# A change to a kernel

A Trainium2 kernel in raw Bass. Each change is traced through the code before it is run; then its result is given, and at the end why.

## The inputs

From the reference program:

~~~python
D_MODEL = 1024
BATCH = 1
SEQ = 1024
DEPTH = 1
DEC_BATCH = 8
DEC_SEQ = 4
PAST_LEN = 2048
PAGE_SIZE = 128
M_HEADS = 4
M_HEAD_DIM = D_MODEL // 8
D_A = M_HEADS * M_HEAD_DIM
CONV_W = 4
M_CHUNK = 128
N_HEADS = 8
HEAD_DIM = D_MODEL // 16
D_B = N_HEADS * HEAD_DIM
KV_GROUPS = 2
HEADS_PER_GROUP = N_HEADS // KV_GROUPS
KV_W = KV_GROUPS * HEAD_DIM
CMP_STRIDE = 16
CMP_BLOCK = 2 * CMP_STRIDE
SLC_BLOCK = 64
N_SELECT = 16
WINDOW = 512
Q_BLOCK = 128
D_FF = -(-8 * D_MODEL // (3 * 256)) * 256
RMS_EPS = 1e-6
NEG = -1e30
BIG = 1e30
SIZES = (2 * D_A, D_A, D_A, M_HEADS, M_HEADS, D_B, KV_W, KV_W, KV_W, KV_W, KV_W, KV_W, 3 * N_HEADS, 2 * D_MODEL)
SPLITS = tuple(int(s) for s in np.cumsum(SIZES)[:-1])
D_IN = sum(SIZES)
kernel_name = "hybrid_mlstm_nsa_decoder_step"
~~~

The reference program's inputs, by name, type and shape:

~~~text
x_prompt: float32 [1, 1024, 1024]
x_sample: float32 [8, 4, 1024]
cache_k_cmp: float32 [1, 160, 128, 2, 64]
cache_v_cmp: float32 [1, 160, 128, 2, 64]
cache_k_slc: float32 [1, 160, 128, 2, 64]
cache_v_slc: float32 [1, 160, 128, 2, 64]
state_k_win: float32 [1, 8, 512, 2, 64]
state_v_win: float32 [1, 8, 512, 2, 64]
state_conv: float32 [1, 8, 3, 1024]
state_C: float32 [1, 8, 4, 128, 128]
state_n: float32 [1, 8, 4, 128]
state_m: float32 [1, 8, 4]
page_table: int32 [8, 16]
norm_mix: float32 [1, 1024]
w_in: float32 [1, 1024, 5408]
b_in: float32 [1, 5408]
conv_w: float32 [1, 4, 1024]
conv_b: float32 [1, 1024]
cmp_pos_k: float32 [1, 32, 64]
cmp_pos_v: float32 [1, 32, 64]
cmp_proj_k: float32 [1, 64, 64]
cmp_proj_v: float32 [1, 64, 64]
m_norm: float32 [1, 512]
w_a: float32 [1, 512, 1024]
w_b: float32 [1, 512, 1024]
w_o: float32 [1, 1024, 1024]
norm_ffn: float32 [1, 1024]
w_ffn_in: float32 [1, 1024, 5632]
w_ffn_out: float32 [1, 2816, 1024]
norm_final: float32 [1024]
~~~

## The kernel

This version passes the check below. Parts that the changes do not touch are left out, as marked.

~~~python
import math
from contextlib import ExitStack
import numpy as np
import concourse.bass as bass
from concourse import mybir
F32 = mybir.dt.float32
I32 = mybir.dt.int32
F32R = mybir.dt.float32r
U32 = mybir.dt.uint32
ALU = mybir.AluOpType
ACT = mybir.ActivationFunctionType
AX = mybir.AxisListType
P = 128
DM = 1024
KD = DM // P
SEQ = 1024
NB, NT = 8, 4
NS_TOK = NB * NT
TOK = SEQ + NS_TOK
QT = SEQ // P
TT = QT + 1
PAST, PAGE = 2048, 128
MH, MD = 4, 128
DA = MH * MD
CW = 4
NH, HD, NG = 8, 64, 2
HG = NH // NG
GD = NG * HD
STRIDE, CBLK = 16, 32
NSUB = PAST // STRIDE
SBLK, NSEL = 64, 16
NBLK = PAST // SBLK + 1
WIN = 512
DFF = 2816
FT = DFF // P
# ... lines 36 to 43 left out
C_AQ, C_KV, C_G, C_MRG = 2056, 2568, 3336, 3360
# ... lines 45 to 47 left out
FFN_RAW = 3
XT = CH // 4
TOKEN_CHUNKS = [(0, 512), (512, 512), (1024, NS_TOK)]
class Chain:
    def __init__(self, eng, sem, start=0):
        self.eng, self.sem, self.n = eng, sem, start
# ... lines 54 to 76 left out
class Compress:
    def __init__(self, k, off, top, spare):
# ... lines 79 to 87 left out
        off = spare
# ... lines 89 to 95 left out
        self.s_x = [k.sem(f"cmp_strides_loaded{i}") for i in range(2)]
# ... lines 97 to 115 left out
    def gather(self, pool, u):
        k = self.k
        if u >= 2:
            pool.wait_ge(self.s_prod, 2 * (u - 1))
        cache = (k.cache_k_cmp, k.cache_v_cmp)[u % 2]
        pool.indirect_dma_start(
            out=self.x[u % 2][:], out_offset=None,
            in_=cache[0].rearrange("q (s j) g d -> (q s) (j g d)", j=STRIDE),
            in_offset=bass.IndirectOffsetOnAxis(ap=k.page_idx[:, u // 2:u // 2 + 1], axis=0))\
            .then_inc(self.s_x[u % 2], 16)
    def load_prompt(self, pool, s_rows, n_rows):
# ... lines 127 to 134 left out
        for kv, src in enumerate((k.o_k_cmp, k.o_v_cmp)):
            pool.dma_start(self.x[u % 2][kv * half_p:(kv + 1) * half_p, :],
                           src[0][0, 0].rearrange("(n j) g d -> n (j g d)", j=STRIDE)).then_inc(self.s_x[u % 2], 16)
    def products(self, dve, u):
        prompt = u == self.NU - 1
        dve.wait_ge(self.s_x[u % 2], 16 * (u // 2 + 1) + 16 * prompt)
# ... lines 141 to 199 left out
class ChunkGates:
# ... lines 201 to 299 left out
    def arguments(self, dve):
# ... lines 301 to 305 left out
        last = self.run[:, P - 1:P]
# ... lines 307 to 311 left out
        dve.tensor_tensor(self.drop[:], self.start[:], last, ALU.subtract).then_inc(self.s_args, 1)
# ... lines 313 to 382 left out
def stage_project(k):
    nc, ps = k.nc, k.ps
    KB, NRAW, NSPLIT, LEAD = 4, 2, 3, 2
# ... lines 386 to 390 left out
    NBK = NJ * PER
# ... lines 392 to 397 left out
    off = k.RING_OFF
    hT_h, hT_l = k.at("fm_hT_h", off, [P, KD, TOK], F32R), k.hT_l
    off += KD * TOK * 4
    raw = [k.at(f"fm_raw{i}", off + i * KB * 512, [P, KB, P]) for i in range(NRAW)]
    off += NRAW * KB * 512
    w_h = [k.at(f"fm_w_h{i}", off + 2 * i * KB * 512, [P, KB, P], F32R) for i in range(NSPLIT)]
    w_l = [k.at(f"fm_w_l{i}", off + (2 * i + 1) * KB * 512, [P, KB, P], F32R) for i in range(NSPLIT)]
# ... lines 405 to 410 left out
    off = k.AT_OFF + 2 * TOK * 4
# ... lines 412 to 426 left out
    s_x = [k.sem(f"x_loaded{i}") for i in range(3)]
# ... lines 428 to 431 left out
    s_raw = [k.sem(f"fm_raw_full{i}") for i in range(NRAW)]
    s_wh, s_wl, s_used = k.sem("fm_w_h"), k.sem("fm_w_l"), k.sem("fm_block_used")
# ... lines 434 to 442 left out
    def w_cols(j, kt):
        w_in = k.w_in[0].rearrange("(k p) n -> p k n", p=P)[:, kt:kt + KB]
        kind, i = feats[j]
# ... lines 446 to 463 left out
        kind, i = feats[j]
        if kind in ("ks", "kw"):
# ... lines 466 to 469 left out
    with nc.Block() as block:
        @block.sync
        def _(sp):
            xp = k.x_prompt[0].rearrange("(t p) d -> p t d", p=P)
            for n, (a, b) in enumerate(lots):
                sp.dma_start(x_all[:, a:b, :], xp[:, a:b, :]).then_inc(s_x[n], 16)
            sp.dma_start(x_all[0:NS_TOK, QT, :], k.x_sample.rearrange("b t d -> (b t) d")).then_inc(s_x[2], 16)
            def load(n):
                if n >= NRAW:
                    sp.wait_ge(s_wl, n - NRAW + 1)
                for cols, src in w_cols(n // PER, n % PER * KB):
                    sp.dma_start(raw[n % NRAW][:, :, cols], src).then_inc(s_raw[n % NRAW], 16)
# ... lines 482 to 505 left out
            for n in range(NRAW, NBK):
# ... lines 507 to 510 left out
                if NBK - 24 <= n < NBK - 8 and n % 2 == 0:
                    part, kd = (n - NBK + 24) // 8, (n - NBK + 24) % 8
                    sp.wait_ge((s_xh, s_xl)[part], KD)
# ... lines 514 to 522 left out
                if n == JO * PER + 4:
                    sp.wait_ge(s_tail_evac, 8)
                    sp.dma_start(k.o_conv[0][0, 0], tail[0:CW - 1, :]).then_inc(s_tail_out, 16)
                    for b in range(NB):
                        first = CW - 1 + NT * b + 1
                        sp.dma_start(k.o_conv[1][0, b], tail[first:first + CW - 1, :]).then_inc(s_tail_out, 16)
# ... lines 529 to 537 left out
        def _(pool):
# ... lines 539 to 551 left out
            def split(n):
                pool.wait_ge(s_wh, n + 1)
                pool.tensor_tensor(w_l[n % NSPLIT][:], raw[n % NRAW][:], w_h[n % NSPLIT][:].bitcast(F32), ALU.subtract)\
                    .then_inc(s_wl, 1)
# ... lines 556 to 567 left out
        def _(act):
# ... lines 569 to 581 left out
            ):
                act.dma_start(rows[first:first + n, :], src).then_inc(s_rows, 16)
# ... lines 584 to 589 left out
            for tt in range(TT):
                if tt in (0, 2, 5):
                    n = (0, 2, 5).index(tt)
                    act.wait_ge(s_x[n], 32 if n == 2 else 16)
# ... lines 594 to 600 left out
            def split(n):
                if n >= NBK:
                    return
                act.wait_ge(s_raw[n % NRAW], full_at[n])
                if n >= NSPLIT:
                    act.wait_ge(s_used, n - NSPLIT + 1)
                act.copy(w_h[n % NSPLIT][:], raw[n % NRAW][:]).then_inc(s_wh, 1)
# ... lines 608 to 701 left out
        def _(dve):
# ... lines 703 to 713 left out
            dve.tensor_scalar(k.rstd_x[:], k.ss_x[:], 1.0 / DM, EPS, ALU.mult, ALU.add).then_inc(s_rstd, 1)
# ... lines 715 to 725 left out
            dve.scalar_tensor_tensor(k.page_idx[:], page_rows[:], 8.0, scratch[:], ALU.mult, ALU.add).then_inc(s_idx, 1)
# ... lines 727 to 783 left out
        def _(pe):
# ... lines 785 to 821 left out
            for n in range(NBK):
# ... lines 823 to 828 left out
                pe.wait_ge(s_wl, n + 1)
# ... lines 830 to 858 left out
    nc, ps = k.nc, k.ps
    V1 = MD + 1
    off = k.SPARE_OFF
# ... lines 862 to 873 left out
    off = k.WORK_OFF
# ... lines 875 to 917 left out
    S = QT
# ... lines 919 to 1269 left out
class SampleTables:
    def __init__(self, k):
        self.half, self.wa = NB // 2, WIN // P
        self.rows = NH * NT
        off = k.KT_OFF
# ... lines 1275 to 1278 left out
        self.same = k.at("same_token", off, [P, P])
# ... lines 1280 to 1284 left out
        self.before = k.at("block_before", off, [P, NBLK, NBLK])
        off += NBLK * NBLK * 4
        assert off <= k.CMP_OFF
        off = k.ROWS_OFF
        self.rel = k.at("slc_distance", off, [P, PAST])
        off += PAST * 4
# ... lines 1291 to 1298 left out
        self.head_hot, self.a_iota, self.win_mask = col("row_head", NH), col("a_iota", self.wa), col("win_mask", self.wa)
# ... lines 1300 to 1305 stand in the diff
        pool.iota(self.ids[:], pattern=[[0, 1]], base=0, channel_multiplier=1).then_inc(self.s_iota, 1)
# ... lines 1307 to 1311 left out
        pool.iota(self.rel_c[:], pattern=[[STRIDE, P]], base=CBLK - 1 - PAST, channel_multiplier=0, **io)
        pool.iota(self.rel[:], pattern=[[1, STRIDE], [STRIDE, NSUB]], base=-PAST, channel_multiplier=0, **io)
# ... lines 1314 to 1357 left out
def stage_nsa_prompt(k):
    nc, ps = k.nc, k.ps
    NCB = SEQ // STRIDE - 1
    LW = k.LW
    WT = LW // P
    SLEN = SEQ + LW + HD
    NS, NPT, NTB, LAG = 2 * HG, 4, 3, 2
    off = k.CMP_END
# ... lines 1366 to 1374 left out
    part = k.at("out_part", off, [P, HG * P])
    off += HG * P * 4
    assert off <= k.TOP
    off = k.ATTN_OFF
# ... lines 1379 to 1384 left out
    assert k.SPARE_OFF + 8192 <= k.HT_OFF
# ... lines 1386 to 1391 left out
    assert off <= k.ROWS_OFF
    batches = [(0, qt) for qt in range(QT)] + [(1, qt) for qt in reversed(range(QT))]
    NBAT = len(batches)
# ... lines 1395 to 1399 left out
    def key_tiles(qt):
        first = max(0, qt - WT + 1)
        return ([(SLC, kt, kt * P, P) for kt in range(qt + 1)]
                + [(WINB, kt, SEQ + (kt - first) * P, P) for kt in range(first, qt + 1)]
                + [(CMP, 0, SEQ + LW, NCB)])
    tiles = [(b, n, t) for b, (_, qt) in enumerate(batches) for n, t in enumerate(key_tiles(qt))]
    first_tile = [min(x for x, t in enumerate(tiles) if t[0] == b) for b in range(NBAT)] + [len(tiles)]
    def steps_at(b, n):
        count = first_tile[b + 1] - first_tile[b]
# ... lines 1409 to 1414 stand in the diff
    s_slc, s_win, s_cmp = k.sem("slc_scaled"), k.sem("win_scaled"), k.sem("cmp_scaled")
# ... lines 1416 to 1418 left out
    s_qh, s_q, s_last = k.sem("queries_h"), k.sem("queries"), k.sem("new_keys_kept")
# ... lines 1420 to 1427 left out
    with nc.Block() as block:
        @block.gpsimd
        def _(pool):
# ... lines 1431 to 1445 left out
            for b, (g, qt) in enumerate(batches):
                own, other = own_rows(g), other_rows(g)
                src = k.aq[own, :, qt * P:(qt + 1) * P]
                if b >= 2:
                    pool.wait_ge(s_b, HG * (b - 1))
                pool.tensor_copy(q_hh[b % 2][own], src).then_inc(s_qh, 1)
                if b % QT < 2:
                    pool.memset(q_l0[b % 2][other].bitcast(F32), 0.0)
                pool.tensor_copy(q_hh[b % 2][other], src).then_inc(s_qh, 1)
                pool.wait_ge(s_qh, 2 * (b + 1))
                pool.tensor_tensor(q_l0[b % 2][own], src, q_hh[b % 2][own].bitcast(F32), ALU.subtract).then_inc(s_q, 1)
# ... lines 1457 to 1462 stand in the diff
                    pool.tensor_copy(k.kT_last[:], k.kT[:, :, SEQ:TOK]).then_inc(s_last, 1)
                    pool.wait_ge(s_last, 1)
            scale_win_cmp(NBAT - 1)
        @block.tensor
        def _(pe):
# ... lines 1468 to 1481 left out
            def scores_win_cmp(u):
# ... lines 1483 to 1486 left out
                first, keys = max(0, qt - WT + 1) * P, (qt + 1) * P
                for a in range(0, keys - first, 512):
                    m = min(512, keys - first - a)
                    ks = k.keys_hl[g][1][:, first + a:first + a + m]
# ... lines 1491 to 1536 left out
        def _(act):
# ... lines 1538 to 1552 left out
            def high_part(x):
                b, n, (_, _, _, m) = tiles[x]
                act.wait_ge(s_turn, x + 1)
                if x >= NPT:
                    act.wait_ge(s_pv, x - NPT + 1)
                act.copy(pt_h[x % NPT][0:m, :], ps[0:m, 4 + x % NTB, :]).then_inc(s_ph, 1)
            def out_part(b):
                g, _ = batches[b]
                act.wait_ge(s_pv, first_tile[b + 1])
                if b:
                    act.wait_ge(s_out, b)
                act.copy(part[own_rows(g), :], ps[other_rows(g), 7, :]).then_inc(s_part, 1)
# ... lines 1565 to 1579 left out
        def _(dve):
            link = Chain(dve, s_chain)
            def room(u):
                b = u // HG
                if b >= 2:
                    dve.wait_ge(s_turn, first_tile[b - 1])
# ... lines 1586 to 1635 left out
            def out_sum(b):
# ... lines 1637 to 1639 left out
                dve.tensor_tensor(k.bT[own, :, qt * P:(qt + 1) * P], ps[own, 7, :].rearrange("p (i q) -> p i q", i=HG),
                                  part[own, :].rearrange("p (i q) -> p i q", i=HG), ALU.add).then_inc(s_out, 1)
# ... lines 1642 to 1650 left out
            for x, (b, n, _) in enumerate(tiles):
# ... lines 1652 to 1654 left out
                    if s == 5:
                        factors(u - 1)
# ... lines 1657 to 1663 stand in the diff
def stage_nsa_samples(k):
    nc, ps = k.nc, k.ps
    HALF = NB // 2
    R = NH * NT
    ROW = STRIDE * GD
    NC = NSUB - 1
    SLC, SNEW, WINC, WNEW, CMP = 0, PAST, PAST + NS_TOK, PAST + NS_TOK + WIN, PAST + 2 * NS_TOK + WIN
    WA = WIN // P
    t = k.sample
    q_pad, new_bias, same, token_of, rel_c, before, rel = (t.q_pad, t.new_bias, t.same, t.token_of, t.rel_c, t.before,
# ... lines 1674 to 1682 stand in the diff
    off = k.QK_OFF
# ... lines 1684 to 1691 stand in the diff
    off += WIN * 4
    xw = [k.at(f"window_rows{i}", off + i * 2048, [P, WA, GD]) for i in range(2)]
    off += 4096
    NTILE = STRIDE + WA + 3
# ... lines 1696 to 1699 left out
    off += WIN * 4
    row_gates = k.at("row_gates", off, [P, 2, 3])
# ... lines 1702 to 1708 stand in the diff
        t = k.at(name, off, [P, n], dtype)
        off += (n * 4 + 31) // 32 * 32
# ... lines 1711 to 1714 left out
    part, imp, rank = col("block_part", NBLK), col("importance", NBLK), col("block_rank", NBLK)
    drop, o_rows = col("block_drop", NBLK), col("out_rows", GD)
    assert off <= k.TOP
    gt = k.at("block_gt", pt_off, [P, NBLK, NBLK])
    eq = k.at("block_eq", pt_off + (NBLK * NBLK * 4 + 31) // 32 * 32, [P, NBLK, NBLK])
# ... lines 1720 to 1728 stand in the diff
    s_tables = k.sem("s_tables_ready")
    s_neg, s_exp, s_pb, s_ranked = k.sem("s_neg_ready"), k.sem("s_exps"), k.sem("s_blocks_ready"), k.sem("s_ranked")
# ... lines 1731 to 1734 left out
    KLOTS = (STRIDE + WA) // 4
    ptiles = ([(SLC + j * P, P) for j in range(STRIDE)] + [(WINC + a * P, P) for a in range(WA)]
# ... lines 1737 to 1743 left out
    for h in range(2):
        points.append(("cmp", h, 0, 0))
        for b in range(HALF):
            points += [("imp", h, b, 0)] * (b == 2) + [("key", h, b, n) for n in range(KLOTS)] + [("score", h, b, 0)]
# ... lines 1748 to 1750 left out
    def units_at(kind, h, b, n):
        if h == 0 and b == 0 and kind in ("cmp", "key", "score"):
# ... lines 1753 to 1757 left out
    for i, point in enumerate(points):
        last = all(units_at(*q) == 0 for q in points[i + 1:])
        unit0.append(UNITS if last else min(UNITS, unit0[-1] + units_at(*point)))
    def blocks_done(i):
        return range(unit0[i] // KB, unit0[i + 1] // KB)
    with nc.Block() as block:
        @block.sync
        def _(sp):
            w_in = k.w_in[0].rearrange("(k p) n -> p k n", p=P)
# ... lines 1767 to 1776 left out
            def gate_weights(m):
                if m >= NBLOCK:
                    return
                if m >= NW:
                    sp.wait_ge(s_wl, m - NW + 1)
                c, kt = C_MRG + m // 2 * P, m % 2 * KB
                sp.dma_start(w_raw[m % NW][:], w_in[:, kt:kt + KB, c:c + P]).then_inc(s_wraw[m % NW], 16)
            windows(0)
            windows(1)
            gate_weights(0)
# ... lines 1787 to 1794 stand in the diff
                if kind in ("score", "value"):
                    windows(2 * HALF * h + HALF * (kind == "value") + b + 2)
                for m in blocks_done(i):
                    gate_weights(m + 2 * NW)
            sp.wait_ge(s_wused, NBLOCK)
            for kd in range(0, KD, 2):
# ... lines 1801 to 1806 stand in the diff
        @block.gpsimd
        def _(pool):
            def gather(n):
                h, kv, b = loads[n]
                if n >= NX:
                    pool.wait_ge(s_slc_used, n - NX + 1)
                cache = (k.cache_k_slc, k.cache_v_slc)[kv]
                pool.indirect_dma_start(
                    out=x[n % NX][:].rearrange("p j x -> p (j x)"), out_offset=None,
                    in_=cache[0].rearrange("q (s j) g d -> (q s) (j g d)", j=STRIDE),
                    in_offset=bass.IndirectOffsetOnAxis(ap=k.page_idx[:, HALF * h + b:HALF * h + b + 1], axis=0))\
                    .then_inc(s_x[n % NX], 16)
            def remainder(m):
                if m >= NBLOCK:
                    return
# ... lines 1822 to 1835 stand in the diff
                        gather(used + NX)
                for m in blocks_done(i):
                    remainder(m + NW)
        @block.tensor
        def _(pe):
            lot = [0]
            def turn(tiles):
# ... lines 1843 to 1845 left out
                for c, (src, rows, m) in enumerate(tiles):
# ... lines 1847 to 1849 left out
            def evacuated(x_):
# ... lines 1851 to 1867 stand in the diff
                if h:
# ... lines 1869 to 1876 left out
            def block_sums(h):
                evacuated(lot[0] - 1)
                pe.wait_ge(s_pb, h + 1)
                pe.matmul(ps[:, 6, 0:NBLK], same[:], part[:], start=True, stop=True).then_inc(s_turn, 1)
                lot[0] += 1
            def keys(h, b, n):
                load = 2 * HALF * h + b
                if n < KLOTS - 1:
                    if n == 0:
                        pe.wait_ge(s_x[load % NX], 16 * (load // NX + 1))
                    turn([(x[load % NX][:, 4 * n + c, :], P, P) for c in range(4)])
# ... lines 1888 to 1890 left out
            def scores(h, b):
                bb, rows, x0 = HALF * h + b, slice(R * b, R * (b + 1)), lot[0] - KLOTS
                for c in range(PAST // 512):
# ... lines 1894 to 1909 left out
            def values(h, b):
# ... lines 1911 to 1913 left out
                pe.wait_ge(s_x[n % NX], 16 * (n // NX + 1))
# ... lines 1915 to 1945 left out
        def evacuate(eng, copy, which, h, n):
# ... lines 1947 to 1968 left out
            if a + 4 <= STRIDE + WA:
                copy(pt[:, a:a + 4, :].rearrange("p c q -> p (c q)"), src).then_inc(s_ev[which], 1)
                return
            for c, (_, m) in enumerate(ptiles[a:a + 4]):
# ... lines 1973 to 1975 left out
        def _(act):
            def high_part(m):
                if m >= NBLOCK:
                    return
                act.wait_ge(s_wraw[m % NW], 16 * (m // NW + 1))
                if m >= NW:
                    act.wait_ge(s_wused, m - NW + 1)
                act.copy(w_h[m % NW][:], w_raw[m % NW][:]).then_inc(s_wh, 1)
            def gate(f):
# ... lines 1985 to 1997 stand in the diff
                                   accum_out=sums[:, 2:3]).then_inc(s_exp, 1)
                elif kind == "key":
# ... lines 2000 to 2002 left out
                elif kind == "soft" and n:
                    act.wait_ge(s_neg, 2 * h + 2)
# ... lines 2005 to 2010 left out
                for m in blocks_done(i):
                    if m % 2:
                        gate(m // 2)
                    high_part(m + NW)
        @block.vector
        def _(dve):
# ... lines 2017 to 2019 left out
            for h in range(2):
# ... lines 2021 to 2024 left out
                dve.tensor_scalar(neg_tops[:, 2:3], tops[:, 2:3], -1.0, None, ALU.mult).then_inc(s_neg, 1)
# ... lines 2026 to 2063 left out
                dropped = drop[:, 0:NBLK - 1].unsqueeze(1).unsqueeze(3).to_broadcast(
                    [P, STRIDE, NBLK - 1, SBLK // STRIDE])
                dve.tensor_tensor(by_block, by_block, dropped, ALU.add)
                first = score[:, WINC:WNEW].rearrange("p (a n) -> p a n", a=WA)[:, :, 0]
                link(dve.tensor_tensor(first, first, win_mask[:], ALU.add))
                dve.tensor_reduce(tops[:, 0:1], score[:, SLC:SNEW + NS_TOK], AX.X, ALU.max)
                link(dve.tensor_reduce(tops[:, 1:2], score[:, WINC:WNEW + NS_TOK], AX.X, ALU.max))
                dve.tensor_scalar(neg_tops[:, 0:2], tops[:, 0:2], -1.0, None, ALU.mult).then_inc(s_neg, 1)
# ... lines 2072 to 2080 left out
                dve.tensor_copy(o_rows[:], ps[:, 4, 0:GD]).then_inc(s_o, 1)
# ... lines 2082 to 2089 left out
def stage_merge(k):
    nc, ps = k.nc, k.ps
# ... lines 2092 to 2098 stand in the diff
    a_l, a_h = k.at("aT_l", k.AT_OFF, [P, MH, TOK], F32R), k.at("aT_h", k.VA_OFF + act_bytes, [P, MH, TOK], F32R)
    assert k.VA_OFF + 2 * act_bytes <= k.AT_OFF
    off = k.QK_OFF
    GT = 512
    GH = (TOK - GT) // 2
# ... lines 2104 to 2108 left out
    w_h = [k.at(f"merge_w_h{i}", off + 2 * i * KB * 512, [P, KB, P], F32R) for i in range(NSPLIT)]
    w_l = [k.at(f"merge_w_l{i}", off + (2 * i + 1) * KB * 512, [P, KB, P], F32R) for i in range(NSPLIT)]
    off += 2 * NSPLIT * KB * 512
    assert off <= k.TOP
    off = k.SPARE2_OFF
    sig = [k.at(f"merge_sigmoid{i}", off + i * TOK * 4, [P, TOK]) for i in range(2)]
    tmp = k.at("merge_product", off + 2 * TOK * 4, [P, NCH, CH])
    assert off + 3 * TOK * 4 <= k.HB_OFF
    k.ffn_raw = [k.at(f"ffn_raw{i}", k.ROWS_OFF + i * KD * 512, [P, KD, P]) for i in range(FFN_RAW)]
    k.s_ffn_raw = [k.sem(f"ffn_raw_full{i}") for i in range(FFN_RAW)]
    off = k.ROWS_OFF + FFN_RAW * KD * 512
    x_rows = k.at("x_rows", off, [P, TT, DM])
    off += TT * DM * 4
    ss = k.at("x1_square_sums", off, [P, TOK])
    square = [k.at(f"x1_square{i}", off + (1 + i) * TOK * 4, [P, TOK]) for i in range(2)]
    assert off + 3 * TOK * 4 <= k.QK_OFF
# ... lines 2125 to 2131 left out
    NBK = len(blocks)
    ends = [src in "ab" or kt0 == KB for src, kt0, _ in blocks]
    product = [sum(ends[:n]) for n in range(NBK)]
    n_dma, full_at = [0] * NRAW, []
# ... lines 2136 to 2145 stand in the diff
    s_sq, s_ss, s_tot, s_rs = k.sem("x1_squared"), k.sem("x1_summed"), k.sem("x1_totals"), k.sem("x1_roots")
    s_ms = k.sem("x1_mean_squares")
# ... lines 2148 to 2156 left out
    with nc.Block() as block:
        @block.sync
        def _(sp):
            w_in = k.w_in[0].rearrange("(k p) n -> p k n", p=P)
# ... lines 2161 to 2166 stand in the diff
                cols = slice(f * P, (f + 1) * P)
                if src == "b":
                    for g in range(NG):
                        sp.dma_start(slot[g * HD:(g + 1) * HD], w_b[g, :, :, cols]).then_inc(full, 16)
                elif src == "a":
                    sp.dma_start(slot[:], w_a[:, :, cols]).then_inc(full, 16)
                elif src == "o":
                    sp.dma_start(slot[:], w_o[:, kt:kt + KB, cols]).then_inc(full, 16)
                else:
                    c = C_MRG + (src == "gate_b") * DM + f * P
                    sp.dma_start(slot[:], w_in[:, kt:kt + KB, c:c + P]).then_inc(full, 16)
# ... lines 2178 to 2183 left out
        def _(pool):
            for f in range(KD):
                pool.wait_ge(s_mul, 2 * (f + 1))
# ... lines 2187 to 2189 left out
            for i in range(XG):
                cols = slice(i * DM // XG, (i + 1) * DM // XG)
                pool.dma_start(x_rows[:, 0:QT, cols], xp[:, :, cols]).then_inc(s_x[i], 16)
                pool.dma_start(x_rows[0:NS_TOK, QT, cols], k.x_sample.rearrange("b t d -> (b t) d")[:, cols])\
                    .then_inc(s_x[i], 16)
# ... lines 2195 to 2200 left out
        def _(act):
            def split(n):
                if n >= NBK:
                    return
                act.wait_ge(s_raw[n % NRAW], full_at[n])
# ... lines 2206 to 2211 stand in the diff
                act.copy(a_h[:, kd, :], k.aT[:, kd, :]).then_inc(s_xh, 1)
            for n, (src, _, f) in enumerate(blocks[:NM]):
# ... lines 2214 to 2216 left out
                        act.copy(b_h[:, kd, :], k.bT[:, kd, :]).then_inc(s_xh, 1)
                if src.startswith("gate") and ends[n]:
# ... lines 2219 to 2229 stand in the diff
                act.copy(y_h[:, kd, :], y[:, kd, :]).then_inc(s_xh, 1)
            def square_tile(f):
# ... lines 2232 to 2235 left out
            for f in range(KD):
                for j, (a, m) in enumerate(TOKEN_CHUNKS):
# ... lines 2238 to 2248 left out
        def _(dve):
            def split(n):
# ... lines 2251 to 2253 left out
                dve.tensor_tensor(w_l[n % NSPLIT][:], raw[n % NRAW][:], w_h[n % NSPLIT][:].bitcast(F32), ALU.subtract)\
# ... lines 2255 to 2262 left out
            for n, (src, _, f) in enumerate(blocks[:NM]):
                split(n + LEAD)
                if n == 0:
                    for kd in range(HG):
                        split_operand(k.bT, b_h, b_l, kd, MH + kd)
# ... lines 2268 to 2274 stand in the diff
                    else:
                        if f:
                            dve.wait_ge(s_y, f)
                        dst = tmp[:]
                    dve.tensor_tensor(dst, sig[part][:].rearrange("p (c n) -> p c n", c=NCH), banks(product[n]), ALU.mult)\
                       .then_inc(s_mul, 1)
# ... lines 2281 to 2290 left out
            for c in range(NCH):
                dve.wait_ge(s_tot, c + 1)
                dve.tensor_scalar(k.rs[:, chunk(c)], ps[:, c, 0:CH], 1.0 / DM, EPS, ALU.mult, ALU.add).then_inc(s_ms, 1)
# ... lines 2294 to 2297 left out
        def _(pe):
# ... lines 2299 to 2302 left out
            for n, (src, kt0, f) in enumerate(blocks):
                p = product[n]
                if kt0 == 0:
                    if src.startswith("gate") and p:
                        pe.wait_ge(s_sig, 2 * f + int(src == "gate_b"))
                    elif src in "ab" and p > 1:
                        pe.wait_ge(s_mul, 2 * f + int(src == "b"))
                    elif src == "o" and f < 2:
                        pe.wait_ge(s_sig, 2 * KD)
                        pe.wait_ge(s_mul, 2 * KD)
# ... lines 2313 to 2323 left out
                if src == "o" and kt0 == 0:
                    if f % (KD // XG) == 0:
                        pe.wait_ge(s_x[f // (KD // XG)], 32)
# ... lines 2327 to 2338 left out
def stage_ffn(k):
    nc, ps = k.nc, k.ps
    HT = TOK // 2
    HC = HT // 2
    KB = KD
    NRAW, NSPLIT, LEAD = FFN_RAW, 3, 2
    raw, s_raw = k.ffn_raw, k.s_ffn_raw
    off = k.ROWS_OFF + NRAW * KB * 512
# ... lines 2347 to 2350 left out
    w_h = [k.at(f"ffn_w_h{i}", off + 2 * i * KB * 512, [P, KB, P], F32R) for i in range(NSPLIT)]
    w_l = [k.at(f"ffn_w_l{i}", off + (2 * i + 1) * KB * 512, [P, KB, P], F32R) for i in range(NSPLIT)]
    off += 2 * NSPLIT * KB * 512
    assert off <= k.TOP
    off = k.SPARE2_OFF + TOK * 4
# ... lines 2356 to 2368 left out
    NBK = len(blocks)
# ... lines 2370 to 2372 left out
    s_silu, s_mul, s_ah, s_al, s_x2 = (k.sem("silu_done"), k.sem("act_multiplied"), k.sem("act_h_ready"),
# ... lines 2374 to 2380 left out
    with nc.Block() as block:
        @block.sync
        def _(sp):
            w_gu = k.w_ffn_in[0].rearrange("(k p) n -> p k n", p=P)
            w_down = k.w_ffn_out[0].rearrange("(k p) n -> p k n", p=P)
            for n, (hf, src, kt, m, f) in enumerate(blocks):
                if n < NRAW:
                    continue
                sp.wait_ge(s_l, n - NRAW + 1)
# ... lines 2390 to 2394 left out
                sp.dma_start(raw[n % NRAW][:, 0:m, :], w).then_inc(s_raw[n % NRAW], 16)
# ... lines 2396 to 2409 left out
        def _(act):
            def split(n):
# ... lines 2412 to 2414 left out
                act.wait_ge(s_raw[n % NRAW], 16 * (n // NRAW + 1))
                if n >= NSPLIT:
                    act.wait_ge(s_used, n - NSPLIT + 1)
                act.copy(w_h[n % NSPLIT][:, 0:m, :], raw[n % NRAW][:, 0:m, :]).then_inc(s_h, 1)
# ... lines 2419 to 2421 left out
            def act_high(u):
                act.wait_ge(s_mul, u + 1)
# ... lines 2424 to 2444 left out
        def _(dve):
            def split(n):
# ... lines 2447 to 2450 left out
                dve.tensor_tensor(w_l[n % NSPLIT][:, 0:m, :], raw[n % NRAW][:, 0:m, :],
                                  w_h[n % NSPLIT][:, 0:m, :].bitcast(F32), ALU.subtract).then_inc(s_l, 1)
# ... lines 2453 to 2471 left out
            for n, (hf, src, kt, m, f) in enumerate(blocks):
                split(n + LEAD)
                u = FT * hf + f
                if src == "up":
                    dve.wait_ge(s_silu, u + 1)
                    dve.wait_ge(s_used, n + 1)
                    dve.tensor_tensor(two(gu[u % 2][:]), two(gu[u % 2][:]), pair(4 * (f % 2) + 2), ALU.mult)\
                       .then_inc(s_mul, 1)
# ... lines 2480 to 2488 left out
        def _(pe):
            for n, (hf, src, kt0, m, f) in enumerate(blocks):
                u = FT * hf + f
                pe.wait_ge(s_l, n + 1)
                if src == "down":
                    if kt0 == 0:
                        if f < 4:
                            pe.wait_ge(s_mul, FT * (hf + 1) - (1 if f < 2 else 0))
# ... lines 2497 to 2502 left out
                else:
                    if src == "gate" and f >= 2:
                        pe.wait_ge(s_mul, u - 1)
# ... lines 2506 to 2510 left out
                for kt in range(m):
                    if src == "gate" and f == 0:
                        pe.wait_ge(s_h2b if hf else s_h2, kt + 1)
                    last = kt0 + kt == (FT if src == "down" else KD) - 1
# ... lines 2515 to 2517 left out
def stage_final(k):
    nc, ps = k.nc, k.ps
    NX = TOK // XT
    off = k.ROWS_OFF
# ... lines 2522 to 2532 left out
    with nc.Block() as block:
# ... lines 2534 to 2572 left out
        def _(dve):
            dve.wait_ge(s_w, 16)
            n_out = 0
            for t in range(NX):
                r = rs[0:XT, t:t + 1]
                dve.wait_ge(s_ss, t + 1)
                dve.tensor_scalar(r, ss[0:XT, t:t + 1], 1.0 / DM, EPS, ALU.mult, ALU.add).then_inc(s_rs, 1)
# ... lines 2580 to 2586 left out
class Kit:
    BASE = 16512
    def __init__(self, nc, ctx):
        self.nc, self.ctx, self.low, self.stage_sems = nc, ctx, 0, []
    def at(self, name, offset, shape, dtype=F32):
        return self.nc.alloc_sbuf_tensor_at(name, shape, dtype, offset=self.BASE + offset)
# ... lines 2593 to 2600 left out
    def sem(self, name):
        s = self.nc.alloc_semaphore(name)
        self.stage_sems.append(s)
        return s
# ... lines 2605 to 2608 left out
    HT_OFF = 15136
    ROWS_OFF = HT_OFF + KD * TOK * 4
    KT_OFF = ROWS_OFF + TT * R_END * 4
    VA_OFF = KT_OFF + 4 * TOK * 4
    AQ_OFF = VA_OFF + (TT * MH * (MD + 1) * 4 + 31) // 32 * 32
    AT_OFF = AQ_OFF + HG * TOK * 4
# ... lines 2615 to 2619 left out
    CMP_END = QK_OFF + (HD + GD) * 4
# ... lines 2621 to 2624 left out
def build(nc, ins, outs):
    with ExitStack() as ctx:
        k = Kit(nc, ctx)
        (k.x_prompt, k.x_sample, k.cache_k_cmp, k.cache_v_cmp, k.cache_k_slc, k.cache_v_slc, k.state_k_win,
         k.state_v_win, k.state_conv, k.state_C, k.state_n, k.state_m, k.page_table, k.norm_mix, k.w_in, k.b_in,
         k.conv_w, k.conv_b, k.cmp_pos_k, k.cmp_pos_v, k.cmp_proj_k, k.cmp_proj_v, k.m_norm, k.w_a, k.w_b, k.w_o,
# ... lines 2631 to 2633 left out
            tuple(outs[2 + 2 * n:4 + 2 * n]) for n in range(10)]
        k.ps = ctx.enter_context(nc.psum_tensor("banks", [P, 8, 512], F32))
# ... lines 2636 to 2641 stand in the diff
        k.decay = k.sb("decay", [P, MH, QT + NB])
        k.neg_m, k.q_p = k.sb("neg_m", [MH * QT, P]), k.sb("gates_by_chunk", [P, P])
        k.neg_m_s, k.q_s = k.sb("neg_m_samples", [MH, NS_TOK]), k.sb("gates_samples", [P, NS_TOK])
        k.kc_p, k.vc_p = k.sb("kcT_prompt", [P, HD]), k.sb("vc_prompt", [P, GD])
        k.gates, k.page_idx = k.sb("branch_gates", [P, TT, NH, 3]), k.sb("page_idx", [P, NB], I32)
# ... lines 2647 to 2653 stand in the diff
        assert k.HB_OFF + 2 * KD * (TOK - 512) * 4 <= k.ROWS_OFF
        k.hT_copy = nc.dram_tensor("hT_copy", [2, P, KD, TOK], F32, kind="Internal").ap()
        k.rows = k.at("token_rows", k.ROWS_OFF, [P, TT, R_END])
        k.kT = k.at("kT_slc_win", k.KT_OFF, [P, 2, TOK])
        k.kc_s = k.at("kcT_samples", k.CMP_OFF, [P, NB, P])
        k.vc_s = k.at("vc_samples", k.CMP_OFF + NB * P * 4, [P, NB, GD])
        k.v_aug = k.at("v_and_ones", k.VA_OFF, [P, TT, MH, MD + 1])
        k.aq = k.at("nsa_qT", k.AQ_OFF, [P, HG, TOK])
# ... lines 2662 to 2665 left out
        k.x1 = k.at("x1T", k.HT_OFF, [P, KD, TOK])
# ... lines 2667 to 2672 left out
_INS = ["x_prompt", "x_sample", "cache_k_cmp", "cache_v_cmp", "cache_k_slc", "cache_v_slc", "state_k_win",
        "state_v_win", "state_conv", "state_C", "state_n", "state_m", "page_table", "norm_mix", "w_in", "b_in",
        "conv_w", "conv_b", "cmp_pos_k", "cmp_pos_v", "cmp_proj_k", "cmp_proj_v", "m_norm", "w_a", "w_b", "w_o",
        "norm_ffn", "w_ffn_in", "w_ffn_out", "norm_final"]
_OUTS = [(1, SEQ, DM), (NB, NT, DM)]
# ... lines 2678 to 2699 left out
~~~

## The check

Each version is built for the chip and then run in the instruction-level simulator with its race detector on. The run must end, and the outputs must be finite and agree with the reference within bounds. A version can fail by a data race, a semaphore race, a deadlock, NaN or inf, wrong values, a read of memory that it has not written, or a refusal by the build. The simulator fills memory that was never written with NaN and refuses most reads of bytes that still belong to an earlier tile.

## Change 1, to the kernel above

~~~diff
--- before.py
+++ after.py
@@ -1300,6 +1300,13 @@
         self.tmp, self.tmp2 = col("row_tmp", 32), col("row_tmp2", 32)
         assert off <= k.ROWS_OFF + QT * R_END * 4
         self.s_iota, self.s_pool = k.sem("s_iotas"), k.sem("s_chain_pool")
+        self.rows0 = k.at("sample_rows0", k.HT_OFF, [P, STRIDE, GD])
+        self.s_rows0 = k.sem("sample_rows_loaded0")
+    def gather_first(self, k, pool):
+        pool.indirect_dma_start(
+            out=self.rows0[:].rearrange("p j x -> p (j x)"), out_offset=None,
+            in_=k.cache_k_slc[0].rearrange("q (s j) g d -> (q s) (j g d)", j=STRIDE),
+            in_offset=bass.IndirectOffsetOnAxis(ap=k.page_idx[:, 0:1], axis=0)).then_inc(self.s_rows0, 16)
     def build(self, pool):
         link = Chain(pool, self.s_pool)
         io = dict(allow_small_or_imprecise_dtypes=True)
@@ -1409,6 +1416,9 @@
         if b + 1 == NBAT:
             return []
         return [s for s in range(2 * HG) if s * count * 3 // (8 * HG) == n]
+    def factors_at(b):
+        count = first_tile[b + 1] - first_tile[b]
+        return max((2 * HG - 1) * count * 3 // (8 * HG) + 1, count - 4)
     k.sample = SampleTables(k)
     s_a, s_b = k.sem("slc_scores"), k.sem("win_cmp_scores")
     s_ta, s_tb = k.sem("slc_biased"), k.sem("win_cmp_biased")
@@ -1457,6 +1467,9 @@
                 pool.wait_ge(s_q, b + 1)
                 if b:
                     scale_win_cmp(b - 1)
+                if b == QT + 1:
+                    k.sample.gather_first(k, pool)
+                    pool.wait_ge(k.sample.s_rows0, 16)
                 if b == NBAT - 1:
                     k.sample.build(pool)
                 if b == 0:
@@ -1657,7 +1670,7 @@
                 low_part(x)
                 if b and n == LAG - 1:
                     out_sum(b - 1)
-                if x + 1 == first_tile[b + 1] and b + 1 < NBAT:
+                if n == factors_at(b) and b + 1 < NBAT:
                     factors((b + 2) * HG - 1)
             k.sample.fill_rows(k, dve, link)
             out_sum(NBAT - 1)
@@ -1674,9 +1687,10 @@
                                                            t.rel)
     slope, head_hot, win_mask = t.slope, t.head_hot, t.win_mask
     GT = 512
-    h_a = [k.at(f"hT_first_{part}", k.HT_OFF + n * KD * GT * 4, [P, KD, GT], F32R) for n, part in enumerate("hl")]
     assert 2 * KD * GT * 4 <= k.ROWS_OFF - k.HT_OFF
     KB, NW, NBLOCK = 4, 2, 4 * KD
+    k.merge_raw = [k.at(f"merge_raw{i}", k.ROWS_OFF + i * KB * 512, [P, KB, P]) for i in range(5)]
+    assert 4 * KB * 512 <= PAST * 4
     w_h = [k.at(f"early_w_h{i}", k.SPARE_OFF + i * 4096, [P, KB, P], F32R) for i in range(NW)]
     w_l = [k.at(f"early_w_l{i}", k.SPARE_OFF + i * 4096 + 2048, [P, KB, P], F32R) for i in range(NW)]
     assert k.SPARE_OFF + NW * 4096 <= k.HT_OFF
@@ -1684,8 +1698,14 @@
     score = k.at("sample_scores", off, [P, CMP + P])
     off += (CMP + P) * 4
     NX = 4
-    x = [k.at(f"sample_rows{i}", (off if i < 2 else k.AQ_OFF) + i % 2 * ROW * 4, [P, STRIDE, GD]) for i in range(NX)]
-    off += 2 * ROW * 4
+    x = [t.rows0, k.at("sample_rows1", off, [P, STRIDE, GD]), k.at("sample_rows2", k.AQ_OFF, [P, STRIDE, GD]),
+         k.at("sample_rows3", k.AQ_OFF + ROW * 4, [P, STRIDE, GD])]
+    off += ROW * 4
+    places = [k.HT_OFF + 8192 * (n + 1) for n in range(3)] + [off]
+    off += 8192
+    h_a = [k.at(f"hT_first{n}", places[n], [P, KD // 2, GT], F32R) for n in range(4)]
+    def h_first(part, kd):
+        return h_a[2 * part + kd // 4][:, kd % 4, :]
     kt = k.at("sample_kT", off, [P, PAST])
     off += PAST * 4
     ktw = k.at("sample_kwT", off, [P, WIN])
@@ -1702,7 +1722,7 @@
     off += 32
     w_raw = [k.at(f"early_w_raw{i}", off + i * KB * 512, [P, KB, P]) for i in range(NW)]
     off += NW * KB * 512
-    sig = [k.at(f"early_sigmoid{i}", off + i * GT * 4, [P, GT]) for i in range(2)]
+    sig = [k.at(f"early_gate{i}", off + i * GT * 4, [P, GT]) for i in range(2)]
     off += 2 * GT * 4
     def col(name, n=1, dtype=F32):
         nonlocal off
@@ -1720,9 +1740,9 @@
     assert 2 * NBLK * NBLK * 4 + 64 <= NTILE * P * 4
     s_chain, s_zero = k.sem("s_chain"), k.sem("s_zeroed")
     s_wraw = [k.sem(f"early_w_raw_full{i}") for i in range(NW)]
-    s_wh, s_wl, s_wused, s_ha = k.sem("early_w_h"), k.sem("early_w_l"), k.sem("early_w_used"), k.sem("hT_first_loaded")
-    s_sig, s_sig_out = k.sem("early_sigmoids"), [k.sem(f"early_sigmoids_stored{i}") for i in range(2)]
-    s_x = [k.sem(f"sample_rows_loaded{i}") for i in range(NX)]
+    s_wh, s_wl, s_wused, s_ha = k.sem("early_w_h"), k.sem("early_w_l"), k.sem("early_w_used"), [k.sem(f"hT_first_loaded{i}") for i in range(4)]
+    s_sig, s_sig_out = k.sem("early_gates"), [k.sem(f"early_gates_stored{i}") for i in range(2)]
+    s_x = [t.s_rows0] + [k.sem(f"sample_rows_loaded{i}") for i in range(1, NX)]
     s_xw = [k.sem(f"window_rows_loaded{i}") for i in range(2)]
     s_turn, s_scores, s_cmp_scores = k.sem("s_k_turned"), k.sem("s_scores_done"), k.sem("s_cmp_scores")
     s_ev = [k.sem("s_turn_evac_act"), k.sem("s_turn_evac_dve")]
@@ -1787,8 +1807,8 @@
             gate_weights(1)
             for kd in range(0, KD, 2):
                 for part in range(2):
-                    sp.dma_start(h_a[part][:, kd:kd + 2, :].bitcast(F32), k.hT_copy[part, :, kd:kd + 2, 0:GT])\
-                      .then_inc(s_ha, 16)
+                    sp.dma_start(h_a[2 * part + kd // 4][:, kd % 4:kd % 4 + 2, :].bitcast(F32),
+                                 k.hT_copy[part, :, kd:kd + 2, 0:GT]).then_inc(s_ha[kd // 2], 16)
             gate_weights(2)
             gate_weights(3)
             for i, (kind, h, b, n) in enumerate(points):
@@ -1801,6 +1821,16 @@
                 for part in range(2):
                     sp.dma_start(k.h_b[part][:, kd:kd + 2, :].bitcast(F32), k.hT_copy[part, :, kd:kd + 2, GT:])\
                       .then_inc(s_hb, 16)
+            sp.wait_ge(s_neg, 4)
+            for n in range(4):
+                f, kt = 0, n % 2 * KB
+                if n == 2:
+                    sp.dma_start(k.merge_raw[n][:], k.w_a[0].rearrange("(k p) n -> p k n", p=P)[:, :, 0:P])\
+                      .then_inc(k.merge_raw_full[n], 16)
+                else:
+                    c = C_MRG + (n == 3) * DM
+                    sp.dma_start(k.merge_raw[n][:], w_in[:, kt if n < 2 else 0:(kt if n < 2 else 0) + KB, c:c + P])\
+                      .then_inc(k.merge_raw_full[n], 16)
             sp.wait_ge(s_hb, 16 * KD)
             for i in range(2):
                 sp.wait_ge(s_sig_out[i], 16 * KD)
@@ -1822,14 +1852,16 @@
                 pool.wait_ge(s_wh, m + 1)
                 pool.tensor_tensor(w_l[m % NW][:], w_raw[m % NW][:], w_h[m % NW][:].bitcast(F32), ALU.subtract)\
                     .then_inc(s_wl, 1)
-            for n in range(NX):
-                gather(n)
+            gather(1)
             pool.memset(padded[:], 0.0).then_inc(s_zero, 1)
             pool.iota(rel_w[:], pattern=[[1, WA], [WA, P]], base=-WIN, channel_multiplier=0,
                       allow_small_or_imprecise_dtypes=True).then_inc(s_tables, 1)
-            remainder(0)
-            remainder(1)
             for i, (kind, h, b, n) in enumerate(points):
+                if (kind, h, b, n) == ("key", 0, 0, 2):
+                    remainder(0)
+                    remainder(1)
+                    gather(2)
+                    gather(3)
                 if kind in ("score", "value"):
                     used = 2 * HALF * h + HALF * (kind == "value") + b
                     if used + NX < len(loads):
@@ -1851,17 +1883,17 @@
                 pe.wait_ge(s_ev[x_ % 2], evacs(x_ % 2, x_) + 1)
             def gate_unit(u):
                 m, kt = u // KB, u % KB
-                if u == 0:
-                    pe.wait_ge(s_ha, 16 * KD)
                 if kt == 0:
                     pe.wait_ge(s_wl, m + 1)
                     if m % 2 == 0 and m:
                         pe.wait_ge(s_sig, m // 2)
                 kd = m % 2 * KB + kt
+                if u < KD and kd % 2 == 0:
+                    pe.wait_ge(s_ha[kd // 2], 32)
                 first, last = kd == 0, kd == KD - 1
-                pe.matmul(ps[:, 7, 0:GT], w_l[m % NW][:, kt, :], h_a[0][:, kd, :], start=first, stop=False)
-                pe.matmul(ps[:, 7, 0:GT], w_h[m % NW][:, kt, :], h_a[1][:, kd, :], start=False, stop=False)
-                mm = pe.matmul(ps[:, 7, 0:GT], w_h[m % NW][:, kt, :], h_a[0][:, kd, :], start=False, stop=last)
+                pe.matmul(ps[:, 7, 0:GT], w_l[m % NW][:, kt, :], h_first(0, kd), start=first, stop=False)
+                pe.matmul(ps[:, 7, 0:GT], w_h[m % NW][:, kt, :], h_first(1, kd), start=False, stop=False)
+                mm = pe.matmul(ps[:, 7, 0:GT], w_h[m % NW][:, kt, :], h_first(0, kd), start=False, stop=last)
                 if kt == KB - 1:
                     mm.then_inc(s_wused, 1)
             def compressed(h):
@@ -1985,13 +2017,14 @@
                 act.wait_ge(s_wused, 2 * f + 2)
                 if f >= 2:
                     act.wait_ge(s_sig_out[f % 2], 16 * (f // 2))
-                act.activation(sig[f % 2][:], ps[:, 7, 0:GT], ACT.Sigmoid,
+                act.activation(sig[f % 2][:], ps[:, 7, 0:GT], ACT.Identity,
                                bias=k.cols[:, k.c_b_mrg + f:k.c_b_mrg + f + 1]).then_inc(s_sig, 1)
                 act.wait_ge(s_sig, f + 1)
-                act.dma_start(k.sig_copy[f], sig[f % 2][:]).then_inc(s_sig_out[f % 2], 16)
-            high_part(0)
-            high_part(1)
+                act.dma_start(k.gate_copy[f], sig[f % 2][:]).then_inc(s_sig_out[f % 2], 16)
             for i, (kind, h, b, n) in enumerate(points):
+                if (kind, h, b, n) == ("key", 0, 0, 2):
+                    high_part(0)
+                    high_part(1)
                 if kind == "cmp":
                     act.wait_ge(s_neg, 2 * h + 1)
                     act.activation(score[:, CMP:CMP + NC], score[:, CMP:CMP + NC], ACT.Exp, bias=neg_tops[:, 2:3],
@@ -2092,7 +2125,7 @@
     KB = 4
     NRAW, NSPLIT, LEAD = 5, 3, 2
     act_bytes = HG * TOK * 4
-    raw = [k.at(f"merge_raw{i}", k.ROWS_OFF + i * KB * 512, [P, KB, P]) for i in range(NRAW)]
+    raw = k.merge_raw
     free = k.ROWS_OFF + NRAW * KB * 512
     b_l, b_h = k.at("bT_l", k.VA_OFF, [P, HG, TOK], F32R), k.at("bT_h", free, [P, HG, TOK], F32R)
     assert free + act_bytes <= k.VA_OFF
@@ -2136,10 +2169,10 @@
     for n, (src, _, _) in enumerate(blocks):
         n_dma[n % NRAW] += NG if src == "b" else 1
         full_at.append(16 * n_dma[n % NRAW])
-    s_raw = [k.sem(f"merge_raw_full{i}") for i in range(NRAW)]
+    s_raw = k.merge_raw_full
     s_h, s_l, s_used = k.sem("w_h_ready"), k.sem("w_l_ready"), k.sem("w_block_used")
     s_xh, s_xl = k.sem("operand_h_ready"), k.sem("operand_l_ready")
-    s_early = [k.sem(f"early_sigmoid_loaded{i}") for i in range(2)]
+    s_early = [k.sem(f"early_gate_loaded{i}") for i in range(2)]
     s_sig, s_mul, s_y = k.sem("merge_sigmoids"), k.sem("merge_products"), k.sem("y_ready")
     s_x = [k.sem(f"x_cols_loaded{i}") for i in range(XG)]
     s_xt, s_xt_copied, s_x1 = k.sem("x_turned"), k.sem("xT_copied"), k.sem("x1_ready")
@@ -2161,6 +2194,8 @@
             w_a, w_o = (w[0].rearrange("(k p) n -> p k n", p=P) for w in (k.w_a, k.w_o))
             w_b = k.w_b[0].rearrange("(g i d) n -> g d i n", g=NG, i=HG)
             for n, (src, kt, f) in enumerate(blocks):
+                if n < 4:
+                    continue
                 if n >= NRAW:
                     sp.wait_ge(s_l, n - NRAW + 1)
                 slot, full = raw[n % NRAW], s_raw[n % NRAW]
@@ -2206,6 +2241,14 @@
                 if n >= NSPLIT:
                     act.wait_ge(s_used, n - NSPLIT + 1)
                 act.copy(w_h[n % NSPLIT][:], raw[n % NRAW][:]).then_inc(s_h, 1)
+            def early_gate(g):
+                if g >= 2 * KD:
+                    return
+                f, part = g // 2, g % 2
+                if f:
+                    act.wait_ge(s_mul, g - 1)
+                act.dma_start(sig[part][:, 0:GT], k.gate_copy[part * KD + f]).then_inc(s_early[part], 16)
+            early_gate(0)
             for n in range(LEAD):
                 split(n)
             for kd in range(MH):
@@ -2219,11 +2262,13 @@
                     part = int(src == "gate_b")
                     if f:
                         act.wait_ge(s_mul, 2 * f - 1 + part)
-                    act.dma_start(sig[part][:, 0:GT], k.sig_copy[part * KD + f]).then_inc(s_early[part], 16)
+                    act.wait_ge(s_early[part], 16 * (f + 1))
+                    act.activation(sig[part][:, 0:GT], sig[part][:, 0:GT], ACT.Sigmoid)
                     act.wait_ge(s_used, n + 1)
                     col = k.c_b_mrg + part * KD + f
                     act.activation(sig[part][:, GT:].rearrange("p (c n) -> p c n", c=2), gate_banks(product[n]),
                                    ACT.Sigmoid, bias=k.cols[:, col:col + 1]).then_inc(s_sig, 1)
+                    early_gate(2 * f + part + 1)
             act.wait_ge(s_used, LAST_GATE)
             for kd in range(KD):
                 act.wait_ge(s_y, kd + 1)
@@ -2268,7 +2313,6 @@
                 if src in "ab":
                     part = int(src == "b")
                     dve.wait_ge(s_sig, 2 * f + part + 1)
-                    dve.wait_ge(s_early[part], 16 * (f + 1))
                     dve.wait_ge(s_used, n + 1)
                     if part == 0:
                         dst = y[:, f, :].rearrange("p (c n) -> p c n", c=NCH)
@@ -2636,6 +2680,7 @@
         (k.rows_stored, k.staged_stored, k.cmp_stored, k.hT_stored, k.windows_stored, k.tail_stored, k.m_stored,
          k.states_stored) = [ctx.enter_context(nc.semaphore(f"{name}_stored")) for name in
                              ("rows", "staged", "cmp_rows", "hT", "windows", "tail", "m", "states")]
+        k.merge_raw_full = [ctx.enter_context(nc.semaphore(f"merge_raw_full{i}")) for i in range(5)]
         k.y_stored = [ctx.enter_context(nc.semaphore(f"y_stored{i}")) for i in range(3)]
         place_constants(k)
         k.gate_cols = k.sb("gate_cols", [P, TT, 4, MH])
@@ -2647,7 +2692,7 @@
         k.n_rows = k.sb("n_rows", [NB * MH + MH, P])
         k.SPARE_OFF = k.low
         k.hT_l = k.at("hT_l", k.HT_OFF, [P, KD, TOK], F32R)
-        k.sig_copy = nc.dram_tensor("sigmoid_copy", [2 * KD, P, 512], F32, kind="Internal").ap()
+        k.gate_copy = nc.dram_tensor("gate_copy", [2 * KD, P, 512], F32, kind="Internal").ap()
         k.HB_OFF = k.HT_OFF - 1024
         k.h_b = [k.at(f"hT_rest_{part}", k.HB_OFF + n * KD * (TOK - 512) * 4, [P, KD, TOK - 512], F32R)
                  for n, part in enumerate("hl")]
~~~

### Trace

1. Hunks in order.
- SampleTables: new `rows0` at HT_OFF (8192 B), semaphore `s_rows0`, and `gather_first`.
- Prompt: `factors_at`; a gather plus wait at `b == QT + 1`; DVE's last `factors` call of a batch moves.
- Samples: `h_a` becomes four 8192 B pieces; `x[0]` becomes `rows0`; `merge_raw` lies over ROWS_OFF; `s_ha` becomes four semaphores; SP preloads four merge blocks; the first splits move to point ("key",0,0,2); the ACT function becomes Identity and the stored copy is `gate_copy`.
- Merge: SP skips n < 4; ACT loads the stored gates through `early_gate` and applies Sigmoid in place; DVE loses its `s_early` wait.
- Kit: five persistent `merge_raw_full` semaphores; the DRAM tensor is renamed.

2. `factors_at`: can it miss its batch? For qt = 0, count is 3: 7*9//32+1 = 2, and count-4 = -1, so n = 2, the last tile. For qt = 7 with WT = 4 assumed, count = 8+4+1 = 13: max(273//32+1, 9) = 9, in 0..12. Every count ≥ 3 gives a value ≤ count-1. The call fires once and always after step s = 7, at n = 7*count*3//32, so the last unit's DVE step precedes it. Whether ACT has the needed exponential queued by then lies in lines 1565 to 1579. ACT presumably follows the same `steps_at`, and DVE comes at least one tile later with four `pt_h` slots. No cycle shows.

3. `gather_first` at b = 9: is HT_OFF free? Before it Pool has passed `pool.wait_ge(s_b, HG * (b - 1))`, which is 32, the window and compressed scores of batches 0..7. Those are all the g = 0 batches. Matmuls complete in program order, so the g = 0 slice scores should be done as well. What occupies HT_OFF during the prompt is not printed. The chosen batch fits buffers belonging to group 0. `page_idx` was written in the projection stage. The DMA is issued from Pool, the right queue for an indirect one, and Pool waits for the full 16.

4. Does `s_rows0` survive into the samples stage? `keys` waits `16 * (load // NX + 1)` = 16 for load 0, and nothing in samples issues load 0 again: Pool starts with `gather(1)`. The semaphore comes from `k.sem`, which appends to `stage_sems`; where these are cleared is left out. `merge_raw_full` was made persistent while `s_rows0` was not, which is a risk. `k.s_ffn_raw` is also a `k.sem` created in one stage and waited on in the next with counts including the earlier loads, so a stage boundary does not by itself imply a clear. This stays open, without a printed fault.

5. `x` cycle: slot 0 has loads 0, 4, 8, 12. Load 4 needs `s_slc_used` ≥ 1 and then raises slot 0 to 32, matching 16*(4//4+1). Slot 2 first loads at ("key",0,0,2), after two remainders. Those wait for `s_wh` 1 and 2, which ACT supplies at that same point from `s_wraw` loads by SP. PE needs only load 0 and earlier evacuations up to there, and `units_at` has a special case for cmp, key and score at h = 0, b = 0, so PE should not ask for weights first. Load 2 is needed only at key(0,2). No cycle.

6. Space: the old pair took 16384 B at `off`; now `sample_rows1` takes 8192 and the fourth `h_a` piece 8192. The other pieces end at HT_OFF + 32768, below HT_OFF + 33792. `h_first(part, kd)` takes piece 2*part + kd//4: kd = 5, part 1 gives piece 3, row 1; the DMA for kd = 4 fills rows 0:2 of it. Each `s_ha[kd//2]` gets two DMAs, 32 in full, and PE waits for 32 at kd = 0, 2, 4, 6 when u < 8.

7. `h_b` against `rows0`: `h_b` spans HT_OFF-1024 to HT_OFF+33792 and covers slot 0. Its load follows `sp.wait_ge(s_wused, NBLOCK)`. Could load 12, read by values(1,0), still be live? `s_wused` 32 comes from the last gate unit on PE, whose queue completes matmuls in order. It is safe if that unit follows values(1,0). `unit0` ends at the last point with nonzero `units_at`; lines 1753 to 1757 are missing. The printed spreading runs to the final unit-bearing point. Whether that is the last value point is not proved.

8. `merge_raw` over `rel`: slots 0..3 take 8192 B, exactly `PAST * 4`. SP waits `s_neg` ≥ 4; ACT's waits `2 * h + 1` and `2 * h + 2` fix two increments per half, so 4 is DVE's negated slice maximum for h = 1. `rel` is a score bias, consumed before that reduction on the in-order DVE. Slot 4 is not written here.

9. Do the preloads match merge blocks 0..3? They load gate_a kt 0, gate_a kt 4, w_a, gate_b kt 0, each one DMA, so `full_at` is 16 for each. For n = 3 the slice is 0:KB with c = C_MRG + DM. This fits the `ends` rule; the block list itself is unprinted. In merge, n = 4 goes to slot 4 with no wait, and n = 5 waits `s_l` ≥ 1. The semaphores are persistent, so the counts continue.

10. `early_gate`: g = 0 and 1 load without a wait. g = 2 has f = 1 and waits `s_mul` ≥ 1, the product that read sig[0]. g = 15 waits for 14, product 13 on sig[1]. ACT reaches g+1's wait after issuing sigmoid g. For g+1 = 2 that follows sigmoid 1, and product 0 depends only on s_sig 1 and PE, so no deadlock. DMA completion is `s_early[part]` ≥ 16*(f+1), and ACT waits for it before the in-place Sigmoid. Two loads on one `s_early` are never in flight together.

11. The in-place Sigmoid has no increment. The next ACTIVATE, on columns GT onward, raises `s_sig`. ScalarE is a strict FIFO, so that completion follows the first one, and DVE waits for `s_sig` 2f+part+1. The removed DVE `s_early` wait is thus replaced by ACT's own. Bias is added once, by Identity before the store; sigmoid follows. Values match. SP waits both `s_sig_out` at 16*KD before the stage ends, so `gate_copy` is complete. Identity and Sigmoid take legal operands.

12. Names: `sample_rows0`, `sample_rows_loaded0`, `merge_raw{i}` are each created once. The buffer `early_gate{i}` and semaphores `early_gates`, `early_gate_loaded{i}` differ. SP's local `kt` and `f` shadow nothing printed that SP needs.

13. Weighing: the riskiest new access is the `h_b` load over `rows0`, closed by `sp.wait_ge(s_wused, NBLOCK)` provided gate units run through the values. Second is the life of `s_rows0` across the stage boundary, which would hang if cleared. Neither is shown to fail by a printed line, so the forecast is a pass.

Verdict before the run: it passes the check (chance of passing: 69 in 100).

### Result

The version passed the check. It also gave the right result on a Trainium2 chip.

## Why change 1 passed

A near version failed with a data race:

~~~text
RaceCondition: Serialization hazard (Pool instruction with Q7 core 4 reading SBUF partitions 64-79 then Pool instruction with Q7 core 0 reading SBUF partitions 64-79): the earlier instruction completes at semaphore $118 >= 16 and engine Pool has only waited for $118 >= 0 when the current instruction issues; two Q7 cores both reading, or both writing, the same 16 SBUF partitions at the same time can corrupt data and hang the Pool engine (seen on trn2 hardware). Make the Pool engine wait for the earlier instruction's completion before it issues the current one.
Earlier instruction:
[cut]
~~~

From that version to this one:

~~~diff
--- before.py
+++ after.py
@@ -1459,6 +1459,4 @@
                 if b >= 2:
                     pool.wait_ge(s_b, HG * (b - 1))
-                if b == QT + 1:
-                    k.sample.gather_first(k, pool)
                 pool.tensor_copy(q_hh[b % 2][own], src).then_inc(s_qh, 1)
                 if b % QT < 2:
@@ -1470,4 +1468,7 @@
                 if b:
                     scale_win_cmp(b - 1)
+                if b == QT + 1:
+                    k.sample.gather_first(k, pool)
+                    pool.wait_ge(k.sample.s_rows0, 16)
                 if b == NBAT - 1:
                     k.sample.build(pool)
~~~

The easiest place to break was the new indirect DMA inside Pool's prompt loop. At `b == QT + 1` (b = 9) `gather_first` makes Pool read `page_idx`. The batch has g = 1, and the near version issued it just before `pool.tensor_copy(q_hh[b % 2][own], src)`, with no wait between them.

The message fits this pair, though its instructions are cut. It gives completion at `$118 >= 16`, the DMA's increment, with Pool having waited only for 0. Core 4 reads partitions 64-79 under the gather. Core 0 then reads 64-79 under a Pool instruction that likely starts at partition 64, as own rows of g = 1 would, because the cores are counted from the operand's start. The rule comes from the message: two Q7 cores must not both read, or both write, the same 16 partitions at once.

This version moves the gather behind `scale_win_cmp(b - 1)` and adds `pool.wait_ge(k.sample.s_rows0, 16)`, so the next batch's copy issues after the full count. The move alone, without the wait, was not run. How `scale_win_cmp` orders its own reads before the gather is left out; the passing check covers it in the simulator. The near version's result on a chip was not run; this version gave the right result there.

The trace in hindsight. The forecast was right, but no step reached the riskiest point. Step 3 recorded that "Pool waits for the full 16" without asking what that prevents: overlap of the gather with the next Pool compute instruction on different cores. Step 13 ranked the `h_b` load and the life of `s_rows0` instead. Step 2's "with WT = 4" is a guess, since `k.LW` is not printed; its bound holds for every count from 3 up. Steps 2, 3, 4, 5, 7 and 9 leaned on left-out lines. The result settles in the simulator that `s_rows0` survives the stage boundary, that HT_OFF is free by b = 9, and that the preloaded blocks match.

To carry over. When an indirect DMA is added on the Pool queue among Pool compute instructions whose operands start at another partition, check that Pool waits for the DMA's full count before the next one that reads the same partitions.
